# A change to a kernel

A Trainium2 kernel in raw Bass for eight cores. Each change is traced through the code before it is run; then its result is given, and at the end why.

## The inputs

From the reference program:

~~~python
D_MODEL = 1024
BATCH = 32
SEQ = 256
DEPTH = 2
DEC_BATCH = 2
DEC_SEQ = 1024
PAST_LEN = 256
GRID_W = 64
ROPE_THETA = 10000.0
EPS = 1e-6
NEG_INF = -1e30
Q_BLOCK = 128
CONV_CH = D_MODEL // 2
CONV_WIDTH = 31
DIFF_HEADS = 4
DIFF_SUB_DIM = 64
DIFF_V_DIM = 2 * DIFF_SUB_DIM
DIFF_WIDTH = DIFF_HEADS * DIFF_V_DIM
HEAD_DIM = 64
GQA_HEADS = D_MODEL // HEAD_DIM
GQA_KV_HEADS = 4
GQA_GROUP = GQA_HEADS // GQA_KV_HEADS
WINDOW = 128
FFN_HIDDEN = -(-8 * D_MODEL // (3 * 256)) * 256
N_MOD = 6
def setup_inputs(seed: int = 0) -> dict:
    key = jax.random.key(seed)
    ks = iter(jax.random.split(key, 40))
    def nrm(shape, scale):
        return jax.random.normal(next(ks), shape, jnp.float32) * scale
    D = D_MODEL
    s = D ** -0.5
    return {
        'x_prompt': nrm((BATCH, SEQ, D), 1.0),
        'x_sample': nrm((DEC_BATCH, DEC_SEQ, D), 1.0),
        'cache_k0': nrm((DEC_BATCH, PAST_LEN, DIFF_HEADS, 2, DIFF_SUB_DIM), 1.0),
        'cache_v0': nrm((DEC_BATCH, PAST_LEN, DIFF_HEADS, DIFF_V_DIM), 1.0),
        'cache_k1': nrm((DEC_BATCH, PAST_LEN, GQA_KV_HEADS, HEAD_DIM), 1.0),
        'cache_v1': nrm((DEC_BATCH, PAST_LEN, GQA_KV_HEADS, HEAD_DIM), 1.0),
        'c': nrm((DEC_BATCH, D), 1.0),
        'c_ctx': nrm((D,), 1.0),
        'l0_mod_w': nrm((D, N_MOD * D), 0.3 * s),
        'l0_mod_b': nrm((N_MOD * D,), 0.02),
        'l0_norm_g': 1.0 + nrm((4, D), 0.02),
        'l0_w_in': nrm((D, 2 * CONV_CH + 3 * DIFF_WIDTH), s),
        'l0_conv_w': nrm((CONV_WIDTH, 1, CONV_CH), CONV_WIDTH ** -0.5),
        'l0_conv_b': nrm((CONV_CH,), 0.02),
        'l0_conv_ln_g': 1.0 + nrm((CONV_CH,), 0.02),
        'l0_conv_ln_b': nrm((CONV_CH,), 0.02),
        'l0_lambda': nrm((4, DIFF_SUB_DIM), 0.1),
        'l0_subln_g': 1.0 + nrm((DIFF_V_DIM,), 0.02),
        'l0_w_out': nrm((CONV_CH + DIFF_WIDTH, D), (CONV_CH + DIFF_WIDTH) ** -0.5),
        'l0_w_gu': nrm((D, 2 * FFN_HIDDEN), s),
        'l0_w_down': nrm((FFN_HIDDEN, D), FFN_HIDDEN ** -0.5),
        'l1_mod_w': nrm((D, N_MOD * D), 0.3 * s),
        'l1_mod_b': nrm((N_MOD * D,), 0.02),
        'l1_norm_g': 1.0 + nrm((4, D), 0.02),
        'l1_w_qkv': nrm((D, (GQA_HEADS + 2 * GQA_KV_HEADS) * HEAD_DIM), s),
        'l1_sink': nrm((GQA_HEADS,), 0.5),
        'l1_w_out': nrm((GQA_HEADS * HEAD_DIM, D), (GQA_HEADS * HEAD_DIM) ** -0.5),
        'l1_w_gu': nrm((D, 2 * FFN_HIDDEN), s),
        'l1_w_down': nrm((FFN_HIDDEN, D), FFN_HIDDEN ** -0.5),
    }
~~~

## The kernel

This version passes the check below. Parts that the changes do not touch are left out, as marked.

~~~python
import math
from contextlib import ExitStack
from itertools import chain
import numpy as np
import concourse.bass as bass
import concourse.mybir as mybir
from concourse.bass_utils import run_bass_kernel_spmd
F32 = mybir.dt.float32
BF16 = mybir.dt.bfloat16
AF = mybir.ActivationFunctionType
ALU = mybir.AluOpType
AX = mybir.AxisListType
D = 1024
FF = 2816
JC = 22
# ... lines 16 to 18 left out
JH = 11
# ... lines 20 to 28 left out
    def mark(self, *events):
        self.n += 1
        self._note(events)
        return self.h, 1
# ... lines 33 to 50 left out
    def take(self, key, at=None):
# ... lines 52 to 61 left out
    def then_inc(self, h, n):
        return self
# ... lines 64 to 71 left out
    def wait_ge(self, h, value):
        if value > self.seen.get(h, 0):
            self.seen[h] = value
            self.e.wait_ge(h, value)
def pull(filler, n):
    for _ in range(n):
        next(filler, None)
def build_program():
# ... lines 80 to 89 left out
    def ready(ev):
        return EV[ev] if counted else (None, 0)
# ... lines 92 to 133 left out
    xT = sb("x", [128, 3, 8, 512], F32)
    hT = sb("h", [128, 3, 8, 512], BF16)
    M = sb("m", [128, 3, 8, 512], F32)
    R1 = sb("r1", [128, 16928], BF16)
    ring = sb("ring", [128, RING], BF16)
    sqr = sb("sqr", [128, 4, 512], BF16)
    rstd_t = sb("rstd", [128, 2, 512], F32)
# ... lines 141 to 163 left out
    def r1(a, n):
        return R1[:, a:a + n]
    zP = [r1(g * 8464, 2288).rearrange("p (c s t) -> p c s t", c=4, s=2) for g in range(2)]
    qP = [r1(g * 8464 + 2288, 2048).rearrange("p (c t) -> p c t", c=4) for g in range(2)]
# ... lines 168 to 186 left out
    def lam_t():
        return M[:, 2, 0, 0:256]
    def v_staged(g, t):
        return M[:, g, 2 + t // 2, (t % 2) * 256:(t % 2) * 256 + 256]
    def xtt(c):
        return M[:, c // 4, 4 + c % 4, :]
# ... lines 193 to 199 stand in the diff
    ACT_DONE = signal("act_done")
    DVE_DONE = signal("dve_done")
# ... lines 202 to 211 left out
    PS = Rotation([b[:, :] for b in banks])
    SQ = Rotation([sqr[:, i, :] for i in range(4)])
    RS = Rotation([rstd_t[:, i, :] for i in range(2)])
    TA = Rotation([tact_t[:, i, :] for i in range(3)])
# ... lines 216 to 226 left out
    def par(l, n, c, g):
        i = (n * 8 + c) * 2 + (1 if g == 2 else 0)
        return mpar[l][:, i:i + 1]
# ... lines 230 to 234 left out
    def plan(tag, n, src):
        start = (PLACE[PIECES[-1][0]][1] + PLACE[PIECES[-1][0]][2]) if PIECES else 0
        if start + n > RING or (tag[0] == "dn" and tag[2:] == (1, 0, 0)):
            start = 0
        i = len(PIECES)
        over = [j for j in range(max(0, i - 16), i)
                if PLACE[PIECES[j][0]][1] < start + n and start < PLACE[PIECES[j][0]][1] + PLACE[PIECES[j][0]][2]]
# ... lines 242 to 247 stand in the diff
    def plan_gu(l, j0, j1, p):
        for j in range(j0, j1):
            plan(("gu", l, j, p), 2048, wgu_d[l][j])
# ... lines 251 to 259 stand in the diff
            plan(("q", 1, i, p), 4096, wq1_d[i])
        for i in range(2):
            plan(("kv", 1, i, p), 2048, wkv1_d[i])
# ... lines 263 to 269 stand in the diff
    for what in (3, 4, 0, 1, 2):
# ... lines 271 to 282 stand in the diff
    plan_qkv(1)
    plan_out(1, 1)
    plan_ffn(1)
# ... lines 286 to 288 left out
    DGRP = [(0, 8), (8, 16), (16, 24), (24, 31)]
    HALO = [(0, 15, 0), (15, 30, 527)]
    ALL = (0, 1, 2, 3, 4, 5, 6, 7)
    NORM_UNITS = 22
    def pe_program(e):
        w = Waiter(e)
        turn = {}
        def piece(tag, b):
            w.wait_ge(*ready(("landed", tag)))
            return wview(tag, b)
        def bank(key, pool):
            turn[pool] = turn.get(pool, -1) + 1
            ap, old = PS.take(key, pool[turn[pool] % len(pool)])
            w.wait_ge(*freed(old))
            return ap
        def sum_part(key, c, W, pool):
            bk = bank((key, "sum"), pool) if c == 0 else PS[(key, "sum")]
            w.wait_ge(*ready((key, "sq", c)))
            ev = [("free", (key, "sq", c))] + ([(key, "sum")] if c == 7 else [])
            e.matmul(bk[:, 0:W], ones_t[:, :], SQ[(key, "sq", c)][:, 0:W], start=c == 0, stop=c == 7).then_inc(*PE_DONE.mark(*ev))
        def h_proj(out, key, wv, c0, hn, h, s0, W, *last):
            for k in range(8):
                w.wait_ge(*ready((hn, "h", k)))
                m = e.matmul(out, wv[:, k, c0:c0 + 128], h[:, k, s0:s0 + W], start=k == 0, stop=k == 7)
            m.then_inc(*PE_DONE.mark(key, *last))
# ... lines 314 to 318 left out
        def mod_piece(l, i, pool):
            wv = piece(("mod", l, i), 512)
            bk = bank(("mod", l, i), pool)
            w.wait_ge(*ready("sc"))
            for fc in range(4):
                for k in range(8):
                    m = e.matmul(bk[:, fc * 2:fc * 2 + 2], wv[:, k, fc * 128:(fc + 1) * 128], sc_t[:, 2 * k:2 * k + 2], start=k == 0, stop=k == 7)
            m.then_inc(*PE_DONE.mark(("used", ("mod", l, i)), ("mod", l, i)))
# ... lines 327 to 339 left out
        def ln_sums(g, pool):
            for what in ("lnx", "lnq"):
                bk = bank((what, g, "sum"), pool)
                for c in range(4):
                    w.wait_ge(*ready((what, g, c)))
                    ev = [("free", (what, g, c))] + ([(what, g, "sum")] if c == 3 else [])
                    e.matmul(bk, ones_t[:, :], SQ[(what, g, c)], start=c == 0, stop=c == 3).then_inc(*PE_DONE.mark(*ev))
# ... lines 347 to 352 left out
        def norms(post, pre, g, W, pool):
            for u in range(NORM_UNITS):
                if 3 <= u <= 10:
                    sum_part(pre, u - 3, W, pool)
                yield
        def mixed_out(l, g, pool, sums_pool):
            x0, W = span(l, g)
            key = ("m", l, g)
            for c in range(8):
                tag = ("out", l, c // 4, 1 if g > 1 - l else 0)
                wv = piece(tag, 512)
                bk = bank(("out", l, g, c), pool)
                for k in range(8):
# ... lines 366 to 375 stand in the diff
        def gate(l, j, g, pool):
            x0, W = span(l, g)
            wv = piece(("gu", l, j, passes(l, g)[0]), 256)
            bg = bank(("gate", l, g, j), pool)
# ... lines 380 to 386 left out
        def gate_up(l, j, g):
            gate(l, j, g, (0, 1, 2, 3, 4, 5))
            up(l, j, g, (0, 1, 2, 3, 4, 5))
        def down(l, half, g, c, pool=(0, 1, 2, 3, 4, 5)):
            x0, W = span(l, g)
            p, last = passes(l, g)
            tag = ("dn", l, half, c, p)
            wv = piece(tag, 128)
            bk = bank(("dn", l, half, g, c), pool)
            for j in range(JH):
                w.wait_ge(*ready(("hid", l, g, half * JH + j)))
                m = e.matmul(bk[:, 0:W], wv[:, j, :], hid(l, j, g, W), start=j == 0, stop=j == JH - 1)
            m.then_inc(*PE_DONE.mark(("dn", l, half, g, c), *([("used", tag)] if g == last else [])))
# ... lines 400 to 431 stand in the diff
            wv = piece(tag, 512)
            for cc in range(2):
                c = 2 * i + cc
                ba = bank(("a", 0, g, c), ALL)
# ... lines 436 to 453 stand in the diff
                bk = bank(("v", 0, g, t), ALL)
                v_proj(bk, ("v", 0, g, t), wv, 0, 512, ("a", 0, g), hT[:, g], t * 128, *([("used", ("in", 0, 4))] if t == 3 and g == 1 else []))
        def p0_scores(i):
            h, s = divmod(i, 4)
            g, so = s // 2, (s % 2) * 256
            for j in range(2):
                bs = bank(("S", 0, i, j), (j,))
                pr = slice(j * 64, (j + 1) * 64)
                w.wait_ge(*ready(("q", 0, g, h, "kept")))
                w.wait_ge(*ready(("k", 0, g, h, "kept")))
# ... lines 464 to 466 left out
        def p0_conv(i):
            c, gi = divmod(i, 4)
            j0, j1 = DGRP[gi]
            w.wait_ge(*ready(("diag", i)))
            dg = DIAG[("diag", i)]
            for g in range(2):
                bk = bank(("conv", g, c), (2 + g,)) if gi == 0 else PS[("conv", g, c)]
# ... lines 474 to 477 left out
        def p0_out(i):
# ... lines 479 to 481 left out
            for qt in range(2):
                bo = bank(("O", 0, i, qt), (4 + qt,))
                for j in range(2):
                    w.wait_ge(*ready(("P", 0, i, j)))
                    for t in range(2):
                        tt = (s % 2) * 2 + t
                        w.wait_ge(*ready(("v", 0, g, tt, "kept")))
# ... lines 489 to 508 left out
        wv = piece(("in", 2, 3), 512)
        for n in range(8):
            c, t = n // 2, n % 2
            bk = bank(("kS", n), ALL)
# ... lines 513 to 518 left out
        wv = piece(("in", 2, 4), 512)
        for t in range(8):
            hn, h = latent(t // 4)
            bk = bank(("vS", t), ALL)
            v_proj(bk, ("vS", t), wv, 0, 512, hn, h, (t % 4) * 128, *([("used", ("in", 2, 4))] if t == 7 else []))
        for i in range(2):
            wv = piece(("in", 2, i), 512)
# ... lines 526 to 533 left out
        wv = piece(("in", 2, 2), 512)
        for c in range(4):
            bk = bank(("qS", c), ALL)
# ... lines 537 to 540 left out
        out_a, out_b = mixed_out(0, 0, (0, 1, 2, 3, 4, 5), (7,)), mixed_out(0, 1, (0, 1, 2, 3, 4, 5), (6,))
# ... lines 542 to 555 left out
        def s0_taps():
            for c in range(4):
                bk = bank(("conv", 2, c), (3,))
                w.wait_ge(*ready(("zm", c)))
                for gi in range(4):
                    i = 16 + c * 4 + gi
                    j0, j1 = DGRP[gi]
# ... lines 563 to 568 left out
        def s0_out(u):
# ... lines 570 to 574 left out
            for qt in range(2):
# ... lines 576 to 578 left out
                for t in range(2):
                    kt = 2 * b + t
                    w.wait_ge(*ready(("vS", kt, "kept") if kt < 8 else ("ctx", 0)))
# ... lines 582 to 587 left out
        na = norms(("m", 0, 0), ("b", 0, 0), 0, 512, (7,))
        nb = norms(("m", 0, 1), ("b", 0, 1), 1, 512, (7,))
# ... lines 590 to 604 left out
            s0_out(u)
        pull(both, 2 * NORM_UNITS)
# ... lines 607 to 619 stand in the diff
        for j in range(JH, JC):
            for g in range(2):
                gate_up(0, j, g)
        da, db, fs = down_last(0, 0), down_last(0, 1), ffn_window()
        na = norms(("f", 0, 0), ("a", 1, 0), 0, 512, (6,))
        nb = norms(("f", 0, 1), ("a", 1, 1), 1, 512, (6,))
        pull(da, 8)
# ... lines 627 to 638 stand in the diff
            for i in range(8):
                wv = piece(("q", 1, i // 4, p), 512)
                bk = bank(("q", 1, g, i), pool)
                h_proj(bk[:, 0:W], ("q", 1, g, i), wv, (i % 4) * 128, hn, h, x0, W, *([("used", ("q", 1, i // 4, p))] if g and i % 4 == 3 else []))
# ... lines 643 to 645 left out
            wv = piece(("kv", 1, 0, p), 256)
            for i in range(2):
                bk = bank(("k", 1, g, i), pool)
# ... lines 649 to 652 left out
            wv = piece(("kv", 1, 1, p), 256)
            for t in range(4):
                if g == 2 and t == 0:
                    swap(("k", 1, 2, 1), 512, XB1, pool)
                bk = bank(("v", 1, g, t), pool)
                v_proj(bk[:, 0:256], ("v", 1, g, t), wv, 0, 256, hn, h, t * 128, *([("used", ("kv", 1, 1, p))] if g and t == 3 else []))
                yield
        def scores1(g, i):
# ... lines 661 to 663 left out
            w.wait_ge(*ready(("q", 1, g, c, "kept")))
            w.wait_ge(*ready(("k", 1, g, c // 4, "kept")))
# ... lines 666 to 669 left out
        def out1(g, i):
# ... lines 671 to 677 left out
            for qt in range(2):
                o = bo[:, (hp * 2 + qt) * 65:(hp * 2 + qt) * 65 + 65]
                for t in range(2):
                    w.wait_ge(*ready(("v", 1, g, 2 * s + t, "kept")))
# ... lines 682 to 708 left out
        def out_s1(i):
# ... lines 710 to 713 left out
            for qt in range(2):
                o = bo[:, (hp * 2 + qt) * 65:(hp * 2 + qt) * 65 + 65]
                kts = [(k2, kt, b0 + qt * 128 - q0) for k2 in range(3) for (kt, b0, q0, n) in S1_TILES[k2] if q0 <= qt * 128 < q0 + n]
                for (k2, kt, col) in kts:
                    pk = ("P", 1, 2, i, k2)
                    w.wait_ge(*ready(pk + ("masked",) if k2 < 2 else pk))
                    w.wait_ge(*ready(("v", 1, 2, kt, "kept") if kt < 4 else ("ctx", 1)))
                    m = e.matmul(o, PP1[pk][:, col:col + 128], v1[2][:, kt, 2 * (c // 4) + hp, 0:65], start=kt == kts[0][1], stop=kt == 5)
            m.then_inc(*PE_DONE.mark(*[("free", ("P", 1, 2, i, k2)) for k2 in range(3)], *([ok] if hp == 1 else [])))
        def attn_s1():
            scores_s(0)
            for i in range(16):
                if i + 1 < 16:
                    scores_s(i + 1)
                yield
                if i % 2 == 1 and i >= 3:
                    turned(("O", 1, 2, i // 2 - 1), (4,))
# ... lines 731 to 756 stand in the diff
            pull(out_b, 1)
            pull(na, 2)
            pull(nb, 1 if i >= 11 else 0)
        pull(na, NORM_UNITS)
# ... lines 761 to 794 left out
    def act_program(e):
# ... lines 796 to 812 left out
        def shifted(key, l, n, g, c, W, h):
            w.wait_ge(*ready((key, "t", c)))
            e.activation(out=h[:, c, 0:W], in_=TD[(key, "t", c)][:, 0:W], func=AF.Identity, bias=par(l, n, c, g), scale=1.0).then_inc(*ACT_DONE.mark((key, "h", c), ("free", (key, "t", c))))
        def copy_out(out, src, ev, *marks):
            w.wait_ge(*ready(ev))
            e.activation(out=out, in_=src, func=AF.Copy, bias=0.0, scale=1.0).then_inc(*ACT_DONE.mark(*marks, ("free", ev)))
        def sigmoid(key, W):
            t, old = TA.take(key + ("sig",))
            w.wait_ge(*freed(old))
            w.wait_ge(*ready(key))
            e.activation(out=t[:, 0:W], in_=PS[key][:, 0:W], func=AF.Sigmoid, bias=0.0, scale=1.0).then_inc(*ACT_DONE.mark(key + ("sig",), ("free", key)))
# ... lines 824 to 848 left out
        def conv_out(g, c):
# ... lines 850 to 855 left out
            e.activation(out=M[:, g, c, :], in_=PS[key], func=AF.Identity, bias=convb_t[:, c:c + 1], scale=1.0).then_inc(*ACT_DONE.mark(("cv", g, c), ("free", key)))
        def ln_in(g):
            for what, fn in (("lnx", AF.Copy), ("lnq", AF.Square)):
                for c in range(4):
# ... lines 860 to 862 left out
                    e.activation(out=buf, in_=M[:, g, c, :], func=fn, bias=0.0, scale=1.0).then_inc(*ACT_DONE.mark((what, g, c)))
        def ln_root(g):
            root(("ln", g), 512, 1.0, TD[("var", g)], ("var", g), ("free", ("var", g)))
        def ln_silu(g):
            for c in range(4):
                w.wait_ge(*ready(("u", g, c)))
                e.activation(out=hT[:, g, c, :], in_=TD[("u", g, c)], func=AF.Silu, bias=lnb_t[:, c:c + 1], scale=lng_t[:, c:c + 1]).then_inc(*ACT_DONE.mark(("mix", 0, g, c), ("free", ("u", g, c))))
# ... lines 870 to 880 left out
        def norms(post, pre, g, W):
            kind, l = pre[0], pre[1]
            x0, Wx = (0, 512) if kind == "a" else span(l, g)
            for u in range(NORM_UNITS):
                if u == 0:
                    rms_root(post, span(post[1], g)[1])
                if 2 <= u <= 9:
                    square(pre, u - 2, W, xT[:, g, u - 2, x0:x0 + W], ("x", post, u - 2))
                if u == 12:
                    rms_root(pre, W)
                if 14 <= u <= 21:
                    shifted(pre, l, 0 if kind == "a" else 3, g, u - 14, W, hT[:, g])
                yield
        def mixed_out(l, g):
            x0, W = span(l, g)
            key = ("m", l, g)
            for c in range(8):
                if l == 1 and g < 2:
# ... lines 899 to 905 stand in the diff
                copy_out(M[:, g, c, 0:W], PS[("out", l, g, c)][:, 0:W], ("out", l, g, c), (key, "M", c))
                if c:
                    square(key, c - 1, W, M[:, g, c - 1, 0:W], (key, "M", c - 1))
# ... lines 909 to 911 left out
        def gate_up(l, j, g):
            x0, W = span(l, g)
            key = ("gate", l, g, j)
            t, old = TA.take(key + ("silu",))
            w.wait_ge(*freed(old))
            w.wait_ge(*ready(key))
            e.activation(out=t[:, 0:W], in_=PS[key][:, 0:W], func=AF.Silu, bias=0.0, scale=1.0).then_inc(*ACT_DONE.mark(key + ("silu",), ("free", key)))
        def down(l, g, c):
            x0, W = span(l, g)
            copy_out(M[:, g, c, 0:W], PS[("dn", l, 0, g, c)][:, 0:W], ("dn", l, 0, g, c), ("F0", l, g, c))
# ... lines 922 to 934 left out
        def down_last(l, g):
            x0, W = span(l, g)
            key = ("f", l, g)
            for c in range(8):
                if c:
                    square(key, c - 1, W, M[:, g, c - 1, 0:W], ("F1", l, g, c - 1))
                yield
            square(key, 7, W, M[:, g, 7, 0:W], ("F1", l, g, 7))
        w.wait_ge(*ready("first"))
        e.activation(out=sc_t[:, :], in_=condT_t[:, :], func=AF.Silu, bias=0.0, scale=1.0).then_inc(*ACT_DONE.mark("sc"))
# ... lines 945 to 966 stand in the diff
        for g in range(2):
            for t in range(4):
                copy_out(M[:, g, 4 + t, :], PS[("v", 0, g, t)], ("v", 0, g, t), ("v", 0, g, t, "staged"))
# ... lines 970 to 1012 left out
        out_a, out_b = mixed_out(0, 0), mixed_out(0, 1)
# ... lines 1014 to 1018 left out
        na = norms(("m", 0, 0), ("b", 0, 0), 0, 512)
        nb = norms(("m", 0, 1), ("b", 0, 1), 1, 512)
# ... lines 1021 to 1039 left out
        ln_in(2)
        s0_in(7)
# ... lines 1042 to 1054 stand in the diff
        for j in range(JH, JC):
            for g in range(2):
                gate_up(0, j, g)
        da, db, fs = down_last(0, 0), down_last(0, 1), ffn_window()
        na = norms(("f", 0, 0), ("a", 1, 0), 0, 512)
        nb = norms(("f", 0, 1), ("a", 1, 1), 1, 512)
        pull(da, 8)
# ... lines 1062 to 1073 stand in the diff
                key = ("q", 1, g, i)
                if g == 2:
# ... lines 1076 to 1079 left out
            for i in range(2):
# ... lines 1081 to 1083 left out
                else:
                    copy_out(M[:, g, i, :], PS[key], key, key + ("staged",))
                yield
            for t in range(4):
                key = ("v", 1, g, t)
# ... lines 1089 to 1094 stand in the diff
            expo(("S", 1, g, 0), ("P", 1, g, 0), PP1, 512)
            expo(("S", 1, g, 1), ("P", 1, g, 1), PP1, 512)
# ... lines 1097 to 1103 left out
        def attn_s1():
            exp_s(0)
            for i in range(16):
                if i + 1 < 16:
# ... lines 1108 to 1133 stand in the diff
            pull(out_b, 1)
            pull(na, 2)
            pull(nb, 1 if i >= 11 else 0)
        pull(na, NORM_UNITS)
# ... lines 1138 to 1174 left out
    def dve_program(e):
        w = Waiter(e)
        def scaled(key, l, n, g, c, W, x, *evs):
            t, old = TD.take((key, "t", c))
            w.wait_ge(*freed(old))
            w.wait_ge(*ready((key, "rstd")))
            e.scalar_tensor_tensor(t[:, 0:W], x, par(l, n, c, g), RS[(key, "rstd")][:, 0:W], ALU.mult, ALU.mult).then_inc(*DVE_DONE.mark((key, "t", c), *([("free", (key, "rstd"))] if c == 7 else []), *evs))
# ... lines 1182 to 1189 left out
        def mod_piece(l, i):
            w.wait_ge(*ready(("mod", l, i)))
            w.wait_ge(*ready(("modb", l)))
            e.tensor_tensor(mpar[l][:, i * 8:i * 8 + 8], PS[("mod", l, i)][:, 0:8], modb_t[:, i * 8:i * 8 + 8], ALU.add).then_inc(*DVE_DONE.mark(("mraw", l, i), ("free", ("mod", l, i))))
# ... lines 1194 to 1206 left out
            e.tensor_copy(out, src).then_inc(*DVE_DONE.mark(key + ("kept",)))
        def glu(ka, kg, W, outs, *done):
            w.wait_ge(*ready(ka))
            w.wait_ge(*ready(kg + ("sig",)))
            for i, (out, a, s) in enumerate(outs):
                last = [("free", ka), ("free", kg + ("sig",)), *done] if i == len(outs) - 1 else []
                e.tensor_tensor(out, a, s, ALU.mult).then_inc(*DVE_DONE.mark(*last))
        def diag(i):
            c, gi = divmod(i % 16, 4)
            j0, j1 = DGRP[gi]
# ... lines 1217 to 1276 left out
        def ln_stats(g):
# ... lines 1278 to 1287 left out
            e.scalar_tensor_tensor(v, PS[("lnq", g, "sum")], 1.0 / 512.0, v, ALU.mult, ALU.subtract).then_inc(*DVE_DONE.mark(("var", g), ("free", ("lnq", g, "sum"))))
            for c in range(4):
                e.tensor_tensor(M[:, g, c, :], M[:, g, c, :], a, ALU.subtract).then_inc(*DVE_DONE.mark(("xc", g, c), *([("free", ("mean", g))] if c == 3 else [])))
        def ln_scaled(g):
            for c in range(4):
                u, old = TD.take(("u", g, c))
                w.wait_ge(*freed(old))
                w.wait_ge(*ready((("ln", g), "rstd")))
                w.wait_ge(*ready(("xc", g, c)))
                e.tensor_tensor(u, M[:, g, c, :], RS[(("ln", g), "rstd")], ALU.mult).then_inc(*DVE_DONE.mark(("u", g, c), *([("free", (("ln", g), "rstd"))] if c == 3 else [])))
# ... lines 1298 to 1304 left out
        def norms(post, pre, g, W):
            kind, l = pre[0], pre[1]
            x0, Wx = (0, 512) if kind == "a" else span(l, g)
            px0, pW = span(post[1], g)
            for u in range(NORM_UNITS):
                if 1 <= u <= 8:
                    added(post, g, u - 1, pW, px0)
                if 13 <= u <= 20:
                    scaled(pre, l, 1 if kind == "a" else 4, g, u - 13, W, xT[:, g, u - 13, x0:x0 + W])
                yield
# ... lines 1315 to 1317 left out
        def gate_up(l, j, g):
            x0, W = span(l, g)
            ku, ks = ("up", l, g, j), ("gate", l, g, j, "silu")
            w.wait_ge(*ready(ku))
            w.wait_ge(*ready(ks))
            e.tensor_tensor(hid(l, j, g, W), TA[ks][:, 0:W], PS[ku][:, 0:W], ALU.mult).then_inc(*DVE_DONE.mark(("hid", l, g, j), ("free", ku), ("free", ks)))
        def halves(l, g, c):
# ... lines 1325 to 1328 left out
            e.tensor_tensor(M[:, g, c, 0:W], M[:, g, c, 0:W], PS[key][:, 0:W], ALU.add).then_inc(*DVE_DONE.mark(("F1", l, g, c), ("free", key)))
        def ffn_window():
# ... lines 1331 to 1336 stand in the diff
                    if half == 1:
                        halves(0, 2, c)
                    yield
        def down_last(l, g):
            for c in range(8):
                halves(l, g, c)
                yield
        e.memset(ones_t[:, :], 1.0).then_inc(*DVE_DONE.mark("ones"))
        for g in range(2):
# ... lines 1346 to 1358 stand in the diff
        lam_v = lam_t()
        e.tensor_tensor(t1[:, 0:64], lam_v[:, 0:64], lam_v[:, 64:128], ALU.mult).then_inc(*DVE_DONE.mark())
        e.tensor_tensor(t1[:, 64:128], lam_v[:, 128:192], lam_v[:, 192:256], ALU.mult).then_inc(*DVE_DONE.mark("lamprod"))
# ... lines 1362 to 1378 stand in the diff
        diag(0)
        for g in range(2):
            for t in range(4):
                keep(("v", 0, g, t), vP[g][:, t, :, 0:128], M[:, g, 4 + t, :].rearrange("p (h e) -> p h e", h=4))
# ... lines 1383 to 1407 left out
        for c in range(4):
            for t in range(2):
                ka, kg = ("aS", t, c), ("gS", t, c)
# ... lines 1411 to 1414 left out
            e.tensor_tensor(zS[:, c, :], zS[:, c, :], valid_t, ALU.mult).then_inc(*DVE_DONE.mark(("zm", c)))
# ... lines 1416 to 1419 left out
        out_a, out_b = mixed_out(), mixed_out()
        pull(out_a, 9)
        pull(out_b, 9)
        na = norms(("m", 0, 0), ("b", 0, 0), 0, 512)
        nb = norms(("m", 0, 1), ("b", 0, 1), 1, 512)
# ... lines 1425 to 1441 left out
        pull(both, 2 * NORM_UNITS)
        heads_apart(("O", 2, 7), [("O", 2, 7, 0), ("O", 2, 7, 1)])
        heads_normed(("O", 2, 7))
# ... lines 1445 to 1457 stand in the diff
        da, db, fs = down_last(0, 0), down_last(0, 1), ffn_window()
        na = norms(("f", 0, 0), ("a", 1, 0), 0, 512)
        nb = norms(("f", 0, 1), ("a", 1, 1), 1, 512)
        pull(da, 8)
# ... lines 1462 to 1473 stand in the diff
                key, i = items[n]
                if n < 8:
# ... lines 1476 to 1506 left out
        def mask_s(i):
            for k2 in range(2):
                pk = ("P", 1, 2, i, k2)
                w.wait_ge(*ready(pk))
                e.tensor_tensor(PP1[pk][:, 0:384], PP1[pk][:, 0:384], mask1_t[:, k2 * 384:(k2 + 1) * 384], ALU.mult).then_inc(*DVE_DONE.mark(pk + ("masked",)))
# ... lines 1512 to 1522 left out
                    heads_out(("O", 1, 2, n), n)
            pair_in(2, 7)
# ... lines 1525 to 1554 stand in the diff
            pull(out_b, 1)
            pull(na, 2)
            pull(nb, 1 if i >= 11 else 0)
        pull(na, NORM_UNITS)
# ... lines 1559 to 1591 left out
        for c in range(8):
            added(("f", 1, 2), 2, c, 256, 128)
# ... lines 1594 to 1604 stand in the diff
                for t in range(2):
                    e.dma_start(out=vS[:, 8 + t, :, 0:128], in_=cv0_d[t * 128:(t + 1) * 128, :].rearrange("p (h e) -> p h e", h=4)).then_inc(*CTX_IN[0].mark16())
# ... lines 1607 to 1613 left out
            for j in BEFORE[i]:
                w.wait_ge(*ready(("used", PIECES[j][0])))
            start = PLACE[tag][1]
            e.dma_start(out=ring[:, start:start + n], in_=src).then_inc(*LANDED[i % NSEM].mark16(("landed", tag)))
    def sp_program(e):
        w = Waiter(e)
        def x_in(n, out, src):
            e.dma_start(out=out, in_=src.rearrange("p (c t) -> p c t", c=8)).then_inc(*X_IN[n].mark16(("xin", n)))
        def store(key, l, g, what, out, src):
            w.wait_ge(*ready(key + ("staged",)))
            e.dma_start(out=out, in_=src).then_inc(*KV_OUT[2 * g + (1 if what == "v" else 0)].mark16(("stored", l, g, what)))
        def store_y(g, ycol):
            x0, W = span(1, g)
            for c in range(8):
                w.wait_ge(*ready(("x", ("f", 1, g), c)))
                e.dma_start(out=yT_d[c * 128:(c + 1) * 128, ycol:ycol + W], in_=xT[:, g, c, x0:x0 + W]).then_inc(*Y_OUT[g].mark16(("y", g)))
# ... lines 1630 to 1640 stand in the diff
                store(("k", 0, g, c), 0, g, "k", k0T_d[c * 128:(c + 1) * 128, g * 512:(g + 1) * 512], M[:, g, c, :])
        for g in range(2):
            for t in range(4):
                store(("v", 0, g, t), 0, g, "v", v0_d[(g * 4 + t) * 128:(g * 4 + t + 1) * 128, :], M[:, g, 4 + t, :])
        for g in range(2):
            w.wait_ge(*ready(("stored", 0, g, "v")))
            w.wait_ge(*ready(("v", 0, g, 3, "kept")))
        for g in range(2):
            e.dma_start(out=M[:, g, 4:8, :], in_=xt_d[:, g * 2048:(g + 1) * 2048].rearrange("p (c t) -> p c t", c=4)).then_inc(*X_IN[3].mark16(("xin", 3)))
# ... lines 1650 to 1696 left out
def _rope_tables(pos):
    p = np.arange(128)
    q = p % 64
    half = q // 32
# ... lines 1701 to 1825 left out
~~~

## The check

Each version is built for the chip and then run in the instruction-level simulator with its race detector on. The run must end, and the outputs must be finite and agree with the reference within bounds. A version can fail by a data race, a semaphore race, a deadlock, NaN or inf, wrong values, a read of memory that it has not written, or a refusal by the build. The simulator fills memory that was never written with NaN and refuses most reads of bytes that still belong to an earlier tile.

## Change 1, to the kernel above

~~~diff
--- before.py
+++ after.py
@@ -193,7 +193,7 @@
     def hid(l, j, g, W):
         i = j % JH
         if l == 0 and g == 2:
-            return r1(15424 + i * 512, 512) if i < 2 else M[:, 1, (i + 6) // 2 if i < 10 else 3, :].bitcast(BF16)[:, (i % 2) * 512:(i % 2) * 512 + 512]
+            return r1(15424 + i * 512, 512) if i < 2 else M[:, 0, (i + 6) // 2 if i < 10 else 3, :].bitcast(BF16)[:, (i % 2) * 512:(i % 2) * 512 + 512]
         return r1(i * 1536 + g * 512, W)
     banks = [stack.enter_context(nc.psum_tensor("ps%d" % i, [128, 512], F32)) for i in range(8)]
     PE_DONE = signal("pe_done")
@@ -242,6 +242,7 @@
         BEFORE.append(over + ([i - NSEM] if i >= NSEM else []))
         PLACE[tag] = (i, start, n)
         PIECES.append((tag, n, src))
+    FIRST_MOD = (2, 3, 0, 1)
     def plan_mod(l, i0, i1):
         for i in range(i0, i1):
             plan(("mod", l, i), 4096, modw_d[l][i])
@@ -251,9 +252,9 @@
     def plan_dn(l, half, p):
         for c in range(8):
             plan(("dn", l, half, c, p), JH * 128, wdn_d[l][half][c])
-    def plan_ffn(l):
+    def plan_ffn(l, j0=0):
         for half in range(2):
-            plan_gu(l, half * JH, half * JH + JH, 0)
+            plan_gu(l, max(j0, half * JH), half * JH + JH, 0)
             plan_dn(l, half, 0)
     def plan_qkv(p):
         for i in range(2):
@@ -263,7 +264,8 @@
     def plan_out(l, p):
         for i in range(2):
             plan(("out", l, i, p), 4096, wout_d[l][i])
-    plan_mod(0, 0, 4)
+    for i in FIRST_MOD:
+        plan_mod(0, i, i + 1)
     for what in range(5):
         plan(("in", 0, what), 4096, win_d[what])
     plan_mod(0, 4, 12)
@@ -271,12 +273,12 @@
         plan(("in", 2, what), 4096, win_d[what])
     plan_out(0, 0)
     plan_mod(1, 0, 12)
+    plan_gu(0, 0, 2, 0)
     plan_out(0, 1)
-    plan_ffn(0)
-    plan_gu(0, 0, 2, 1)
+    plan_ffn(0, 2)
+    plan_gu(0, 0, JH, 1)
+    plan_dn(0, 0, 1)
     plan_qkv(0)
-    plan_gu(0, 2, JH, 1)
-    plan_dn(0, 0, 1)
     plan_gu(0, JH, JC, 1)
     plan_dn(0, 1, 1)
     plan_out(1, 0)
@@ -366,10 +368,10 @@
                     w.wait_ge(*ready(("mix", l, g, k)))
                     m = e.matmul(bk[:, 0:W], wv[:, k, (c % 4) * 128:(c % 4 + 1) * 128], hT[:, g, k, 0:W], start=k == 0, stop=k == 7)
                 m.then_inc(*PE_DONE.mark(("out", l, g, c), *([("used", tag)] if g in (1 - l, 2) and c % 4 == 3 else [])))
-                if c >= 2:
-                    sum_part(key, c - 2, W, sums_pool)
-                yield
-            for c in (6, 7):
+                if c >= 3:
+                    sum_part(key, c - 3, W, sums_pool)
+                yield
+            for c in (5, 6, 7):
                 sum_part(key, c, W, sums_pool)
         def passes(l, g):
             return (1, 2) if l == 0 and g == 2 else (0, 1) if l == 0 else (0, 2)
@@ -400,32 +402,32 @@
         def ffn_window():
             for half in range(2):
                 for j in range(half * JH, half * JH + JH):
-                    pool = (0, 1, 2, 3, 4, 5) if j < 2 else (5, 6, 7)
+                    pool = (0, 1, 2, 3, 4, 5) if half == 0 else (5, 6, 7)
                     gate(0, j, 2, pool)
                     yield
                     up(0, j, 2, pool)
                     yield
                 for c in range(8):
-                    down(0, half, 2, c, (5, 6))
-                    if half == 1 and c >= 2:
-                        sum_part(("f", 0, 2), c - 2, 512, (7,))
+                    down(0, half, 2, c, (0, 1, 2, 3, 4, 5) if half == 0 else (5, 6))
+                    if half == 1 and c >= 3:
+                        sum_part(("f", 0, 2), c - 3, 512, (7,))
                     yield
-            for c in (6, 7):
+            for c in (5, 6, 7):
                 sum_part(("f", 0, 2), c, 512, (7,))
         def down_last(l, g):
             x0, W = span(l, g)
             key = ("f", l, g)
             for c in range(8):
                 down(l, 1, g, c)
-                if c >= 2:
-                    sum_part(key, c - 2, W, (7,))
-                yield
-            for c in (6, 7):
+                if c >= 3:
+                    sum_part(key, c - 3, W, (7,))
+                yield
+            for c in (5, 6, 7):
                 sum_part(key, c, W, (7,))
         w.wait_ge(*ready("ones"))
         for c in range(8):
             sum_part(("a", 0, 0), c, 512, (6,))
-        for i in range(4):
+        for i in FIRST_MOD:
             mod_piece(0, i, (7,))
         def glu0(i, g):
             tag = ("in", 0, i)
@@ -436,18 +438,21 @@
                 h_proj(ba, ("a", 0, g, c), wv, cc * 128, ("a", 0, g), hT[:, g], 0, 512)
                 bg = bank(("g", 0, g, c), ALL)
                 h_proj(bg, ("g", 0, g, c), wv, 256 + cc * 128, ("a", 0, g), hT[:, g], 0, 512, *([("used", tag)] if cc == 1 and g == 1 else []))
+        def heads0(n, what, g):
+            wv = piece(("in", 0, n), 512)
+            for c in range(4):
+                bk = bank((what, 0, g, c), ALL)
+                h_proj(bk, (what, 0, g, c), wv, c * 128, ("a", 0, g), hT[:, g], 0, 512, *([("used", ("in", 0, n))] if c == 3 and g == 1 else []))
         glu0(0, 0)
+        glu0(1, 0)
         for c in range(8):
             sum_part(("a", 0, 1), c, 512, ALL)
-        glu0(1, 0)
+        heads0(2, "q", 0)
         glu0(0, 1)
         glu0(1, 1)
-        for n, what in ((2, "q"), (3, "k")):
-            wv = piece(("in", 0, n), 512)
-            for g in range(2):
-                for c in range(4):
-                    bk = bank((what, 0, g, c), ALL)
-                    h_proj(bk, (what, 0, g, c), wv, c * 128, ("a", 0, g), hT[:, g], 0, 512, *([("used", ("in", 0, n))] if c == 3 and g == 1 else []))
+        heads0(2, "q", 1)
+        for g in range(2):
+            heads0(3, "k", g)
         wv = piece(("in", 0, 4), 512)
         for g in range(2):
             for t in range(4):
@@ -607,13 +612,17 @@
         ln_sums(2, (0, 1, 2))
         turned(("O", 2, 7), (6,))
         out_s = mixed_out(0, 2, (0, 1, 2, 3, 4, 5), (7,))
+        ns = norms(("m", 0, 2), ("b", 0, 2), 2, 512, (6,))
+        for j in range(2):
+            for g in range(2):
+                gate_up(0, j, g)
         pull(out_s, 8)
-        ns = norms(("m", 0, 2), ("b", 0, 2), 2, 512, (6,))
-        for j in range(JH):
+        for j in range(2, JH):
             for g in range(2):
                 gate_up(0, j, g)
                 pull(out_s, 1)
-                pull(ns, 0 if j + g == 0 else 2 if j < 3 else 1)
+                pull(ns, 0 if j + g == 2 else 2 if j < 5 else 1)
+        pull(ns, NORM_UNITS)
         for c in range(8):
             for g in range(2):
                 down(0, 0, g, c)
@@ -627,12 +636,12 @@
         for c in range(8):
             pull(db, 1)
             pull(da, 1)
-            pull(na, 2)
-        for c in range(4):
+            pull(na, 1)
+        for u in range(30):
             pull(fs, 1)
             pull(db, 1)
-            pull(na, 2)
-            pull(nb, 1)
+            pull(na, 1)
+            pull(nb, 1 if u >= 8 else 0)
         def proj1(g, pool):
             hn, h, p = ("a", 1, g), hT[:, g], g // 2
             x0, W = span(1, g)
@@ -731,26 +740,26 @@
                 out_s1(i)
             turned(("O", 1, 2, 7), (4,))
         pa, pb, ps = proj1(0, (0, 1, 2, 3, 4, 5)), proj1(1, (0, 1, 2, 3, 4, 5)), proj1(2, (5, 6, 7))
-        for u in range(14):
-            pull(pa, 1)
-            pull(nb, 1 + u % 2)
+        pull(pa, 14)
         pull(nb, NORM_UNITS)
         pull(pb, 14)
         out_a, out_b, out_s = mixed_out(1, 0, (5,), (7,)), mixed_out(1, 1, (5,), (7,)), mixed_out(1, 2, (0, 1, 2, 3, 4, 5), (7,))
+        ns = norms(("f", 0, 2), ("a", 1, 2), 2, 512, (6,))
         for i, _ in enumerate(attn1(0)):
-            pull(fs, 1 + i % 2)
-        ns = norms(("f", 0, 2), ("a", 1, 2), 2, 512, (6,))
+            if i < 22:
+                pull(fs, 1 if i % 3 else 2)
+            else:
+                pull(fs, 1 if i == 22 else 0)
+                pull(ns, 1)
         na = norms(("m", 1, 0), ("b", 1, 0), 0, 512, (6,))
         nb = norms(("m", 1, 1), ("b", 1, 1), 1, 512, (6,))
         for i, _ in enumerate(attn1(1)):
-            if i < 9:
-                pull(fs, 1)
-            elif i < 20:
-                pull(ns, 2)
+            if i < 12:
+                pull(ns, 1)
                 pull(out_a, 1)
             else:
-                pull(na, 1 if i == 20 else 0)
-                pull(ps, 1)
+                pull(na, 1 if i == 12 else 0)
+                pull(ps, 1 if i % 3 else 0)
         ns = norms(("m", 1, 2), ("b", 1, 2), 2, 256, (6,))
         pull(ps, 14)
         for i, _ in enumerate(attn_s1()):
@@ -899,7 +908,7 @@
                     w.wait_ge(*ready(("stored", 1, g, "v")))
                     w.wait_ge(*ready(("stored", 1, g, "k")))
                     w.wait_ge(*ready(("v", 1, g, 3, "kept")))
-                if l == 1 and g == 1:
+                if l == 1 and g == 0:
                     w.wait_ge(*ready(("dn", 0, 1, 2, 7)))
                 if l == 0 and g == 1:
                     w.wait_ge(*ready(("qS", 3, "roped")))
@@ -945,22 +954,28 @@
         for c in range(8):
             square(("a", 0, 0), c, 512, xT[:, 0, c, :], ("xin", 0))
         rms_root(("a", 0, 0), 512)
-        for c in range(8):
-            shifted(("a", 0, 0), 0, 0, 0, c, 512, hT[:, 0])
+        for c in (0, 2, 4, 6):
+            w.wait_ge(*ready((("a", 0, 0), "t", c)))
+            w.wait_ge(*ready(("mraw", 0, c // 4)))
+            e.activation(out=hT[:, 0, c, :], in_=M[:, 0, c, :], func=AF.Identity, bias=par(0, 0, c, 0), scale=1.0).then_inc(*ACT_DONE.mark((("a", 0, 0), "h", c)))
+        for c in range(2):
+            sigmoid(("g", 0, 0, c), 512)
         for c in range(8):
             square(("a", 0, 1), c, 512, xT[:, 1, c, :], ("xin", 1))
+        for c in range(2, 4):
+            sigmoid(("g", 0, 0, c), 512)
         rms_root(("a", 0, 1), 512)
+        for c in range(4):
+            copy_out(qP[0][:, c, :], PS[("q", 0, 0, c)], ("q", 0, 0, c), ("q", 0, 0, c, "kept"))
         for c in range(8):
             shifted(("a", 0, 1), 0, 0, 1, c, 512, hT[:, 1])
         w.wait_ge(*ready("lamsum"))
         e.activation(out=lamw[:, 2:4], in_=lamw[:, 0:2], func=AF.Exp, bias=0.0, scale=1.0).then_inc(*ACT_DONE.mark("lamexp"))
         e.activation(out=sink_t[:, :], in_=sink_t[:, :], func=AF.Exp, bias=0.0, scale=1.0).then_inc(*ACT_DONE.mark("sink"))
-        for g in range(2):
-            for c in range(4):
-                sigmoid(("g", 0, g, c), 512)
-        for g in range(2):
-            for c in range(4):
-                copy_out(qP[g][:, c, :], PS[("q", 0, g, c)], ("q", 0, g, c), ("q", 0, g, c, "kept"))
+        for c in range(4):
+            sigmoid(("g", 0, 1, c), 512)
+        for c in range(4):
+            copy_out(qP[1][:, c, :], PS[("q", 0, 1, c)], ("q", 0, 1, c), ("q", 0, 1, c, "kept"))
         for g in range(2):
             for c in range(4):
                 copy_out(M[:, g, c, :], PS[("k", 0, g, c)], ("k", 0, g, c), ("k", 0, g, c, "staged"))
@@ -1042,13 +1057,17 @@
         ln_root(2)
         ln_silu(2)
         out_s = mixed_out(0, 2)
+        ns = norms(("m", 0, 2), ("b", 0, 2), 2, 512)
+        for j in range(2):
+            for g in range(2):
+                gate_up(0, j, g)
         pull(out_s, 8)
-        ns = norms(("m", 0, 2), ("b", 0, 2), 2, 512)
-        for j in range(JH):
+        for j in range(2, JH):
             for g in range(2):
                 gate_up(0, j, g)
                 pull(out_s, 1)
-                pull(ns, 0 if j + g == 0 else 2 if j < 3 else 1)
+                pull(ns, 0 if j + g == 2 else 2 if j < 5 else 1)
+        pull(ns, NORM_UNITS)
         for c in range(8):
             for g in range(2):
                 down(0, g, c)
@@ -1062,12 +1081,12 @@
         for c in range(8):
             pull(db, 1)
             pull(da, 1)
-            pull(na, 2)
-        for c in range(4):
+            pull(na, 1)
+        for u in range(30):
             pull(fs, 1)
             pull(db, 1)
-            pull(na, 2)
-            pull(nb, 1)
+            pull(na, 1)
+            pull(nb, 1 if u >= 8 else 0)
         def proj1(g):
             W = span(1, g)[1]
             for i in range(8):
@@ -1089,6 +1108,8 @@
                 if g == 2:
                     copy_out(v1[2][:, t, :, 0:64], PS[key][:, 0:256].rearrange("p (k e) -> p k e", k=4), key, key + ("kept",))
                 else:
+                    if g == 0:
+                        w.wait_ge(*ready(("dn", 0, 0, 2, 7)))
                     copy_out(v_staged(g, t), PS[key][:, 0:256], key, key + ("staged",))
                 yield
         def attn1(g):
@@ -1108,26 +1129,26 @@
                     exp_s(i + 1)
                 yield
         pa, pb, ps = proj1(0), proj1(1), proj1(2)
-        for u in range(14):
-            pull(pa, 1)
-            pull(nb, 1 + u % 2)
+        pull(pa, 14)
         pull(nb, NORM_UNITS)
         pull(pb, 14)
         out_a, out_b, out_s = mixed_out(1, 0), mixed_out(1, 1), mixed_out(1, 2)
+        ns = norms(("f", 0, 2), ("a", 1, 2), 2, 512)
         for i, _ in enumerate(attn1(0)):
-            pull(fs, 1 + i % 2)
-        ns = norms(("f", 0, 2), ("a", 1, 2), 2, 512)
+            if i < 22:
+                pull(fs, 1 if i % 3 else 2)
+            else:
+                pull(fs, 1 if i == 22 else 0)
+                pull(ns, 1)
         na = norms(("m", 1, 0), ("b", 1, 0), 0, 512)
         nb = norms(("m", 1, 1), ("b", 1, 1), 1, 512)
         for i, _ in enumerate(attn1(1)):
-            if i < 9:
-                pull(fs, 1)
-            elif i < 20:
-                pull(ns, 2)
+            if i < 12:
+                pull(ns, 1)
                 pull(out_a, 1)
             else:
-                pull(na, 1 if i == 20 else 0)
-                pull(ps, 1)
+                pull(na, 1 if i == 12 else 0)
+                pull(ps, 1 if i % 3 else 0)
         ns = norms(("m", 1, 2), ("b", 1, 2), 2, 256)
         pull(ps, 14)
         for i, _ in enumerate(attn_s1()):
@@ -1331,6 +1352,9 @@
             for half in range(2):
                 for j in range(half * JH, half * JH + JH):
                     yield
+                    if j == JC - 1:
+                        w.wait_ge(*ready(("stored", 1, 0, "v")))
+                        w.wait_ge(*ready(("v", 1, 0, 3, "kept")))
                     gate_up(0, j, 2)
                     yield
                 for c in range(8):
@@ -1346,13 +1370,20 @@
             e.memset(R1[:, g * 8464:g * 8464 + 2288], 0.0).then_inc(*DVE_DONE.mark("zpad"))
             e.memset(vP[g][:, :, :, 128:130], 1.0).then_inc(*DVE_DONE.mark("vones0"))
         w.wait_ge(*ready("first"))
-        for i in range(4):
+        for i in FIRST_MOD[:2]:
             mod_piece(0, i)
         mod_end(0, 0)
-        for g in range(2):
-            w.wait_ge(*ready(("xin", g)))
-            for c in range(8):
-                scaled(("a", 0, g), 0, 1, g, c, 512, xT[:, g, c, :])
+        key = ("a", 0, 0)
+        w.wait_ge(*ready(("xin", 0)))
+        w.wait_ge(*ready((key, "rstd")))
+        for c in range(8):
+            e.scalar_tensor_tensor(M[:, 0, c, :], xT[:, 0, c, :], par(0, 1, c, 0), RS[(key, "rstd")], ALU.mult, ALU.mult).then_inc(*DVE_DONE.mark((key, "t", c), *([("free", (key, "rstd"))] if c == 7 else [])))
+        for i in FIRST_MOD[2:]:
+            mod_piece(0, i)
+            w.wait_ge(*ready(("mraw", 0, i)))
+            for c in (4 * i + 1, 4 * i + 3):
+                w.wait_ge(*ready((key, "t", c)))
+                e.tensor_scalar(hT[:, 0, c, :], M[:, 0, c, :], par(0, 0, c, 0), None, ALU.add).then_inc(*DVE_DONE.mark((key, "h", c)))
         w.wait_ge(*ready("consts"))
         t1, old = TD.take("lam")
         w.wait_ge(*freed(old))
@@ -1362,17 +1393,22 @@
         w.wait_ge(*ready("lamprod"))
         e.reduce_sum(lamw[:, 0:1], t1[:, 0:64], AX.X).then_inc(*DVE_DONE.mark())
         e.reduce_sum(lamw[:, 1:2], t1[:, 64:128], AX.X).then_inc(*DVE_DONE.mark("lamsum", ("free", "lam")))
+        def glu_context(g):
+            for c in range(4):
+                ka, kg = ("a", 0, g, c), ("g", 0, g, c)
+                glu(ka, kg, 512, [(zP[g][:, c, :, 15:271], PS[ka].rearrange("p (s t) -> p s t", s=2),
+                                   TA[kg + ("sig",)].rearrange("p (s t) -> p s t", s=2))], ("z", g, c))
+        w.wait_ge(*ready("zpad"))
+        glu_context(0)
+        w.wait_ge(*ready(("xin", 1)))
+        for c in range(8):
+            scaled(("a", 0, 1), 0, 1, 1, c, 512, xT[:, 1, c, :])
         w.wait_ge(*ready("lamexp"))
         e.tensor_tensor(lamw[:, 4:5], lamw[:, 3:4], lamw[:, 2:3], ALU.subtract).then_inc(*DVE_DONE.mark("lamdiff"))
         w.wait_ge(*ready("lamdiff"))
         e.tensor_scalar(lamw[:, 5:6], lamw[:, 4:5], -LAM_INIT0, None, ALU.add).then_inc(*DVE_DONE.mark())
         e.tensor_scalar(lamw[:, 6:7], subg_t[:, 0:1], 1.0 - LAM_INIT0, None, ALU.mult).then_inc(*DVE_DONE.mark("lam"))
-        w.wait_ge(*ready("zpad"))
-        for g in range(2):
-            for c in range(4):
-                ka, kg = ("a", 0, g, c), ("g", 0, g, c)
-                glu(ka, kg, 512, [(zP[g][:, c, :, 15:271], PS[ka].rearrange("p (s t) -> p s t", s=2),
-                                   TA[kg + ("sig",)].rearrange("p (s t) -> p s t", s=2))], ("z", g, c))
+        glu_context(1)
         for g in range(2):
             for c in range(4):
                 keep(("k", 0, g, c), kP[g][:, c, :], M[:, g, c, :])
@@ -1445,13 +1481,17 @@
         ln_stats(2)
         ln_scaled(2)
         out_s = mixed_out()
+        ns = norms(("m", 0, 2), ("b", 0, 2), 2, 512)
+        for j in range(2):
+            for g in range(2):
+                gate_up(0, j, g)
         pull(out_s, 8)
-        ns = norms(("m", 0, 2), ("b", 0, 2), 2, 512)
-        for j in range(JH):
+        for j in range(2, JH):
             for g in range(2):
                 gate_up(0, j, g)
                 pull(out_s, 1)
-                pull(ns, 0 if j + g == 0 else 2 if j < 3 else 1)
+                pull(ns, 0 if j + g == 2 else 2 if j < 5 else 1)
+        pull(ns, NORM_UNITS)
         for j in range(JH, JC):
             for g in range(2):
                 gate_up(0, j, g)
@@ -1462,12 +1502,12 @@
         for c in range(8):
             pull(db, 1)
             pull(da, 1)
-            pull(na, 2)
-        for c in range(4):
+            pull(na, 1)
+        for u in range(30):
             pull(fs, 1)
             pull(db, 1)
-            pull(na, 2)
-            pull(nb, 1)
+            pull(na, 1)
+            pull(nb, 1 if u >= 8 else 0)
         def proj1(g):
             items = [(("q", 1, g, i), i) for i in range(8)] + [(("k", 1, g, i), i) for i in range(2)]
             def turned_by_place(n):
@@ -1525,30 +1565,29 @@
         pa, pb, ps = proj1(0), proj1(1), proj1(2)
         for g in range(2):
             e.memset(v1[g][:, :, :, 64:66], 1.0).then_inc(*DVE_DONE.mark(("vones1", g)))
-        for u in range(14):
-            pull(pa, 1)
-            pull(nb, 1 + u % 2)
+        pull(pa, 14)
         pull(nb, NORM_UNITS)
         pull(pb, 14)
         out_a, out_b, out_s = mixed_out(), mixed_out(), mixed_out()
-        w.wait_ge(*ready(("stored", 1, 1, "v")))
+        ns = norms(("f", 0, 2), ("a", 1, 2), 2, 512)
         for i, _ in enumerate(attn1(0)):
-            pull(fs, 1 + i % 2)
-        ns = norms(("f", 0, 2), ("a", 1, 2), 2, 512)
+            if i < 22:
+                pull(fs, 1 if i % 3 else 2)
+            else:
+                pull(fs, 1 if i == 22 else 0)
+                pull(ns, 1)
         na = norms(("m", 1, 0), ("b", 1, 0), 0, 512)
         nb = norms(("m", 1, 1), ("b", 1, 1), 1, 512)
         for i, _ in enumerate(attn1(1)):
-            if i < 9:
-                pull(fs, 1)
-            elif i < 20:
-                if i == 16:
+            if i < 12:
+                pull(ns, 1)
+                pull(out_a, 1)
+            else:
+                if i == 12:
                     e.memset(v1[2][:, :, :, 64:66], 1.0).then_inc(*DVE_DONE.mark(("vones1", 2)))
                     w.wait_ge(*ready(("rope", 1)))
-                pull(ns, 2)
-                pull(out_a, 1)
-            else:
-                pull(na, 1 if i == 20 else 0)
-                pull(ps, 1)
+                pull(na, 1 if i == 12 else 0)
+                pull(ps, 1 if i % 3 else 0)
         ns = norms(("m", 1, 2), ("b", 1, 2), 2, 256)
         pull(ps, 14)
         for i, _ in enumerate(attn_s1()):
@@ -1594,11 +1633,9 @@
     def pool_program(e):
         w = Waiter(e)
         for i, (tag, n, src) in enumerate(PIECES):
-            if tag == ("mod", 0, 3):
+            if tag == ("in", 0, 1):
                 for t, d in ((ident_t, ident_d), (perm_t, perm_d)):
                     e.dma_start(out=t[:, :], in_=d[:, :]).then_inc(*TABLES.mark16("tables"))
-            if tag == ("mod", 0, 0):
-                w.wait_ge(*ready(("xin", 0)))
             if tag == ("in", 2, 1):
                 w.wait_ge(*ready("attended0"))
                 e.dma_start(out=kS[:, :, 1024:1280], in_=ck0T_d.rearrange("p (c t) -> p c t", c=4)).then_inc(*CTX_IN[0].mark16())
@@ -1630,11 +1667,12 @@
         for t, d in ((condT_t, condT_d), (modb_t, modb_d[0]), (gn_t, gn_d[0])):
             e.dma_start(out=t[:, :], in_=d[:, :]).then_inc(*FIRST.mark16("first", ("modb", 0)))
         x_in(0, xT[:, 0, :, :], xp_d[0])
-        w.wait_ge(*ready(("landed", ("mod", 0, 1))))
+        w.wait_ge(*ready(("landed", ("in", 0, 0))))
         x_in(1, xT[:, 1, :, :], xp_d[1])
         e.dma_start(out=lam_t(), in_=lam_d[:, :]).then_inc(*CONSTS.mark16("consts"))
         for t, d in ((subg_t, subg_d), (sink_t, sink_d), (convw_t, convw_d), (convb_t, convb_d), (lng_t, lng_d), (lnb_t, lnb_d)):
             e.dma_start(out=t[:, :], in_=d[:, :]).then_inc(*CONSTS.mark16("consts"))
+        w.wait_ge(*ready(("landed", ("in", 0, 3))))
         x_in(2, xT[:, 2, :, :], xe_d)
         for g in range(2):
             for c in range(4):
~~~

### Trace

Step 1, hunks in order.
- hid: layer-0 g=2 moves from M[:,1] rows 3..7 to M[:,0] rows 3..7.
- FIRST_MOD and plan_*: ring order of mod, gu, out, qkv pieces.
- PE mixed_out, ffn_window, down_last: sums trail by 3 instead of 2; window banks change.
- PE start: FIRST_MOD; glu0(1,0) and q of g=0 move before g=1.
- out_s: gate_up j=0,1 moves ahead, on PE, ACT, DVE.
- Loops after down_last: na pulled once per trip, 30 fs pulls.
- attn1 loops: new schedule of fs, ns, out_a, na, ps on three engines.
- ACT mixed_out: the dn wait moves to g=0; v staging and DVE j=21 gain waits.
- ACT/DVE start: h of g=0 through M[:,0], odd chunks on DVE.
- Pool and SP: table, xin and landed waits move.

Step 2, first modulation. `par` indexes (n*8+c)*2, and piece i writes columns i*8..i*8+7, so pieces 2,3 are n=1 (scale) and 0,1 are n=0 (shift). DVE takes 2,3, scales into M[:,0,c], then takes 0,1. ACT does c=0,2,4,6 after `("mraw", 0, c // 4)`; DVE does c=1,3 and 5,7. All eight h events exist. The body of mod_end is left out. M[:,0] is reused by k staging, whose ACT copy waits for a PE product that waited on all eight h events, so the odd-chunk reads on DVE are over. That closes it.

Step 3, can the new glu order lock? Banks ALL: glu0(0,0) takes 0..3, glu0(1,0) takes 4..7, and the sum of ("a",0,1) takes bank 0, held by ("a",0,0,0). DVE frees that in glu_context(0), c=0, needing sigmoid 0, which ACT issues before the squares. The squares then drain through PE sums, and sigmoids 2,3 follow before q needs bank 4. Three 4096 pieces must be resident together; proj1 already needs 4096+4096+2048+2048 resident, which is 12288. No lock.

Step 4, is the moved hid safe? Half 0 writes rows 4..7, then row 3 at j=10. Readers `added(("f",0,0))` run on DVE at na units 1..8, done by u=0 of the 30-loop; row 4 is first written at u=5. v_staged(0,2..3) is row 3: ACT waits `("dn", 0, 0, 2, 7)` first. The half-1 write of row 3 (j=21) waits `("stored", 1, 0, "v")` and the kept event. mixed_out(1,0) waits `("dn", 0, 1, 2, 7)`. What else hidden code keeps in M[:,0] is not printed. On printed lines it is ordered.

Step 5, fs counts. Half 0 has 11*2+8 = 30 yields, matching 30 pulls. In attn1(0), i<22 gives 22+8 = 30 pulls; i=22 gives the tail. If attn1 yields 32 times (the old 4+48+9 pulls fit 60 yields plus a tail), ns gets 10 there and 12 in attn1(1), which is NORM_UNITS. The counts agree.

Step 6, the slower sums against SQ. `SQ = Rotation([sqr[:, i, :] for i in range(4)])` has four slots; take's body is left out, and in its plain meaning a fifth square waits for the sum of the fourth before it. Within one stream: the ACT square c-1 at step c needs sum c-5, which PE issues at step c-2. Safe.

Step 7, down_last(0,1) mixed with na, one pull each. ACT order: f0, f1, a0, f2, a1, f3, a2, f4, a3... PE order: trip 3 f0,a0; trip 4 f1,a1; trip 5 f2,a2. f3 needs the slot of f1, summed in trip 4 before a1; f4 needs f2, summed in trip 5 before a2. Every need is issued ahead of the PE wait that depends on it. Here the na pull was cut from 2 to 1.

Step 8, does the same mixture occur elsewhere at the old rate? Yes: after `for i, _ in enumerate(attn_s1()):` the unchanged lines are `pull(out_b, 1)`, `pull(na, 2)`, on PE and ACT alike. out_b is mixed_out(1,1), now trailing by 3. na had one pull, at i == 12 of attn1(1), so unit 0 is spent; trip i of attn_s1 runs units 2i+1 and 2i+2.

ACT squares (b = the norm ("b",1,0), unit u squares u-2; m = ("m",1,1), trip i squares i-1):
- trip 0: b0.
- trip 1: m0, b1, b2.
- trip 2: m1, b3, b4.

In slot order: b0 in slot 0, m0 in 1, b1 in 2, b2 in 3, m1 in 0 (after b0), b3 in 1 (after m0), up to the rotation's offset.

PE sums (unit u sums u-3; mixed_out at c sums c-3):
- trip 0: none.
- trip 1: units 3,4 give b0, b1.
- trip 2: out_b c=2, and `if c >= 3` is false, so no sum; then units 5,6 give b2, b3.
- trip 3: m0 would come here.

Step 9, follow the wait. In trip 2 PE runs `w.wait_ge(*ready((key, "sq", c)))` for b3. ACT must first make b3, which takes the slot of m0 and waits for `("free", (("m",1,1), "sq", 0))`. That mark sits on PE's matmul for m0, issued at out_b c=3 in trip 3, behind PE's stalled wait for b3. Both queues run in order, so neither moves.

Could another SQ user shift the pairing? The printed attn_s1 of PE shows none; ACT's exp_s body is left out, and its masks and P tiles use PP1. An extra square would shorten the distance, not lengthen it.

Did the earlier lag avoid it? With `c >= 2`, trip 2 sums m0 before b2 and b3, so slot 1 is free in time; trip 3 sums m1 before b4, b5, as b5 needs. The old code had exactly that margin, and the change consumes it.

Step 10, remaining places. ns after out_s runs two units per pull alone, with out_s's tail already issued, so four slots suffice: sq6 needs sum 2, issued one pull earlier. gate_up for j=0,1 precedes out_s in the ring plan as on PE. plan_ffn(0, 2) starts half 1 at 11. The out_a trips in attn1(1): m3 needs b-free of ("a",1,2) sum 7, issued at trip 0; fine.

Step 11, forecast. The slot cycle between PE and ACT in trip 2 of attn_s1 is fixed by program order and arises on every schedule. No earlier race or wrong value was found on the printed lines. The run is expected to stop with PE waiting for the fourth square of ("b",1,0) and ACT waiting for the first ("m",1,1) slot.

Verdict before the run: it deadlocks (chance of passing: 5 in 100).

### Result

The version deadlocked.

~~~text
DeadlockException: Deadlock detected!
simulate(): machine quiescent with 5 timeline(s) still parked — deadlock:
  Core 0: ACT waits for PE, PE waits for ACT.
  Core 0: ACT is stuck at I-10236 (EventSemaphore, just before kernel.py:810): pe_done (Sem100) is 1020 and must be >= 1027. PE I-6240 (Matmult, kernel.py:310) would add 1, but comes 1 instruction after I-6239, where PE is stuck; 311 more instructions would add to it.
  Core 0: PE is stuck at I-6239 (EventSemaphore, just before kernel.py:310): act_done (Sem101) is 843 and must be >= 844. ACT I-10238 (Activation, kernel.py:810) would add 1, but comes 2 instructions after I-10236, where ACT is stuck; 237 more instructions would add to it.
  Core 0: DVE is stuck at I-12390 (EventSemaphore, just before kernel.py:1551): act_done (Sem101) is 843 and must be >= 846. ACT I-10238 (Activation, kernel.py:810) would add 1, but comes 2 instructions after I-10236, where ACT is stuck; 237 more instructions would add to it.
  Core 0: PL is stuck at I-13160 (EventSemaphore, just before kernel.py:1654): pe_done (Sem100) is 1020 and must be >= 1105. PE I-6240 (Matmult, kernel.py:310) would add 1, but comes 1 instruction after I-6239, where PE is stuck; 311 more instructions would add to it.
  Core 0: SP is stuck at I-13318 (EventSemaphore, just before kernel.py:1666): dve_done (Sem102) is 828 and must be >= 1019. DVE I-12391 (TensorTensor, kernel.py:1551) would add 1, but comes 1 instruction after I-12390, where DVE is stuck; 250 more instructions would add to it.
~~~

## Trying a fix

Step 9 found this cycle. PE at kernel.py:310 needs act_done 844, the square b3. ACT before line 810 needs pe_done 1027, the sum of m0. From 1020 the marks are b3, out_s1(2), likely three for scores_s(4), out_b c=3, then m0: seven. Sums in out_b must trail by two.

~~~diff
--- before.py
+++ after.py
@@ -358,5 +358,5 @@
                     sum_part(pre, u - 3, W, pool)
                 yield
-        def mixed_out(l, g, pool, sums_pool):
+        def mixed_out(l, g, pool, sums_pool, lag=3):
             x0, W = span(l, g)
             key = ("m", l, g)
@@ -369,8 +369,8 @@
                     m = e.matmul(bk[:, 0:W], wv[:, k, (c % 4) * 128:(c % 4 + 1) * 128], hT[:, g, k, 0:W], start=k == 0, stop=k == 7)
                 m.then_inc(*PE_DONE.mark(("out", l, g, c), *([("used", tag)] if g in (1 - l, 2) and c % 4 == 3 else [])))
-                if c >= 3:
-                    sum_part(key, c - 3, W, sums_pool)
-                yield
-            for c in (5, 6, 7):
+                if c >= lag:
+                    sum_part(key, c - lag, W, sums_pool)
+                yield
+            for c in range(8 - lag, 8):
                 sum_part(key, c, W, sums_pool)
         def passes(l, g):
@@ -744,5 +744,5 @@
         pull(nb, NORM_UNITS)
         pull(pb, 14)
-        out_a, out_b, out_s = mixed_out(1, 0, (5,), (7,)), mixed_out(1, 1, (5,), (7,)), mixed_out(1, 2, (0, 1, 2, 3, 4, 5), (7,))
+        out_a, out_b, out_s = mixed_out(1, 0, (5,), (7,)), mixed_out(1, 1, (5,), (7,), 2), mixed_out(1, 2, (0, 1, 2, 3, 4, 5), (7,), 2)
         ns = norms(("f", 0, 2), ("a", 1, 2), 2, 512, (6,))
         for i, _ in enumerate(attn1(0)):
~~~

With lag 2, PE sums m0 before b3, m1 before b5 and m2 before b7, so every fourth-back slot is freed in time. The layer-1 out_s also gets lag 2, because its left-out pulls were written for it. All other sums keep lag 3. No count of marks or space changes. The remaining risk is the layer-1 down_last, whose pulls are left out, and a hidden reuse of M[:,0] late in the run. Chance of passing: 82 in 100.

The patched version passed the check.

The run confirms that lag 2 in `out_b` cures the deadlock; the patched version was not run on a chip. The `out_s` hunk was not tested alone and rests on a guess at left-out pulls. "Sums in out_b must trail by two" is too strong: pulling `na` once per trip beside `out_b`, as step 7's mixture does, would also free the slots in time by the order of squares and sums. The longer lag is given up in these two streams.

## Why change 1 failed

The rule comes from the code: a square may take a used slot of `SQ` only after the sum that read the slot's earlier square, and PE has to issue that sum ahead of any wait that depends on the new square. Before the change, `if c >= 2` protected these lines. A chip would hang too (not run): the Trainium skill's "Debugging Trainium Hangs" counts unsatisfiable semaphore waits among the causes of hangs.

The trace in hindsight. The forecast was right, by the right cause. Steps 8 and 9 decided it, and the message's counts fit them.

Step 10 is false in one place: "sq6 needs sum 2, issued one pull earlier". Sum 2 is at unit 5, in the third pull that advances `ns`; square 6 is at unit 8, in the fifth, so two pulls earlier. Step 1 says that Pool's `xin` wait moves; the diff drops it.

Step 6 rested on the unseen `take`; the reported wait fits its plain reading. Step 4 rested on printed lines only, and step 5 inferred 32 yields of `attn1`. The patched version keeps the `hid` move, the pull counts, and the lag of 3 in `down_last`, `ffn_window`, layer 0's `mixed_out` and layer 1's `out_a`, so those doubts closed rightly as far as the simulator shows.

To carry over. When a change delays the consumer of a shared rotation, list producer and consumer order at every site that uses it, with all the streams that share it there at their actual pull rates. Check that each slot's release is issued before the consumer's wait for the item that needs that slot.
